# A change to a kernel

A Trainium2 kernel in Tile. Each change is traced through the code before it is run; then its result is given, and at the end why.

## The inputs

From the reference program:

~~~python
D_MODEL = 2048
BATCH = 1
SEQ = 256
DEPTH = 1
S5_WIDTH = D_MODEL // 2
S5_GROUP = 16
S5_GROUPS = S5_WIDTH // S5_GROUP
S5_STATE = 64
S5_DT_MIN = 0.001
S5_DT_MAX = 0.1
DN_HEADS = 8
DN_DK = 128
DN_DV = 128
DN_QK_WIDTH = DN_HEADS * DN_DK
DN_V_WIDTH = DN_HEADS * DN_DV
DN_CONV = 4
DN_CHUNK = 64
DN_DT_MIN = 0.001
DN_DT_MAX = 0.1
FFN_DIM = 5632
FFN_CONV = 3
NORM_EPS = 1e-6
OFF_U = S5_WIDTH
OFF_QKV = OFF_U + 2 * DN_QK_WIDTH + DN_V_WIDTH
OFF_Z = OFF_QKV + DN_V_WIDTH
OFF_BETA = OFF_Z + DN_HEADS
OFF_ALPHA = OFF_BETA + DN_HEADS
OFF_GS = OFF_ALPHA + D_MODEL
N_IN = OFF_GS + D_MODEL
SPLITS = [OFF_U, OFF_QKV, OFF_Z, OFF_BETA, OFF_ALPHA, OFF_GS]
D_MIX = D_MODEL
D_POOL = D_MIX // 2
POOL_WINDOWS = (2, 4, 8, 16)
N_POOL_GROUPS = len(POOL_WINDOWS)
POOL_GROUP_DIM = D_POOL // N_POOL_GROUPS
D_GLA = D_MIX - D_POOL
GLA_HEADS = 4
GLA_DV = D_GLA // GLA_HEADS
GLA_DK_TOTAL = D_GLA // 2
GLA_DK = GLA_DK_TOTAL // GLA_HEADS
GLA_GATE_RANK = 16
CHUNK = 64
D_FF = 5632
def setup_inputs(seed=0):
    out = dict(first_inputs(seed))
    for name, value in second_inputs(seed + 1).items():
        if name != "x":
            out[name + "_2"] = value
    return out
def setup_inputs(seed=0):
    import zlib
    import numpy as np
    out = dict(_drawn_inputs(seed))
    spreads = {}
    factors = {'mix_norm_w': 3.553,
     's5_log_dt': 32.184,
     's5_a_re': 64.0,
     's5_a_im': 32.008,
     's5_b_re': 44.0,
     's5_b_im': 46.04,
     's5_c_re': 44.688,
     's5_c_im': 45.016,
     'dn_norm_w': 7.213,
     'ffn_norm_w': 3.218,
     'ffn1_norm_2': 3.116,
     'b_alpha_2': 8.0,
     'gla_norm_2': 22.491,
     'ffn2_norm_2': 8.0,
     'final_norm_2': 8.491,
     'pool_scale_2': 3.169}
    for name, (base, spread) in spreads.items():
        noise = np.random.default_rng([zlib.crc32(name.encode()), seed]).standard_normal(out[name].shape)
        drawn = base * np.exp(spread * noise) if base else spread * noise
        out[name] = __import__('jax').numpy.asarray(drawn.astype(out[name].dtype))
    for name, factor in factors.items():
        out[name] = (out[name] * factor).astype(out[name].dtype)
    return out
~~~

## The kernel

This version passes the check below. Parts that the changes do not touch are left out, as marked.

~~~python
import itertools
import math
from contextlib import ExitStack
import numpy as np
import concourse.bass as bass
import concourse.tile as tile
from concourse import mybir
from concourse._compat import with_exitstack
F32 = mybir.dt.float32
F32R = mybir.dt.float32r
I32 = mybir.dt.int32
AF = mybir.ActivationFunctionType
ALU = mybir.AluOpType
PSUM = bass.MemoryType.PSUM
P = 128
T = 256
D = 2048
KT = D // P
EPS = 1e-6
HEADS = 8
FT = 44
NS = 32
PC = {}
# ... lines 24 to 32 left out
NPC = _n
CC = {}
# ... lines 35 to 38 left out
NCC = _n
NC1 = P
@with_exitstack
def tile_kernel(ctx: ExitStack, tc: tile.TileContext, A, out):
    nc = tc.nc
    act, dve, pe, pool_e, sp = nc.scalar, nc.vector, nc.tensor, nc.gpsimd, nc.sync
    const = ctx.enter_context(tc.tile_pool(name="const", bufs=1))
    wp = ctx.enter_context(tc.tile_pool(name="wp", bufs=3))
    hp = ctx.enter_context(tc.tile_pool(name="hp", bufs=2))
    xp = ctx.enter_context(tc.tile_pool(name="xp", bufs=1))
    ev = ctx.enter_context(tc.tile_pool(name="ev", bufs=2))
    pg = ctx.enter_context(tc.tile_pool(name="pg", bufs=4, space=PSUM))
    px = ctx.enter_context(tc.tile_pool(name="px", bufs=4, space=PSUM))
    side_full = [False]
    def bank():
        if side_full[0]:
            return pg.tile([P, 512], F32, tag="pt", name="side2")
        return px.tile([P, 512], F32, tag="side", name="side")
    def v3(ap, b):
        return ap.rearrange("p (a b) -> p a b", b=b)
    prm = const.tile([P, NPC], F32, name="prm")
    def quarter(q, name, keep=None):
        t = xp.tile([P, 4, T], F32, tag=f"x{q}", name=f"{name}{q}")
        if keep is not None:
            keep.append(t)
        return [t[:, i, :] for i in range(4)]
    def load_w(src, n=1024):
        raw = wp.tile([P, n], F32, tag="wr", bufs=4, name="wr")
        sp.dma_start(out=raw, in_=src)
        return raw
    x0, xq0 = [], []
    for q in range(4):
        t = xp.tile([P, 4, T], F32, tag=f"x{q}", name=f"x{q}")
        sp.dma_start(out=t, in_=A["x"][q])
        x0 += [t[:, i, :] for i in range(4)]
        xq0.append(t)
        if q == 0:
            sp.dma_start(out=prm[:, :KT], in_=A["prm"][:, :KT])
            raw0 = [load_w(A["w_u"][i]) for i in range(2)]
    sp.dma_start(out=prm[:, KT:], in_=A["prm"][:, KT:])
    def par(name, i=0, n=1):
        o, _ = PC[name]
        return prm[:, o + i : o + i + n]
    ones_mean = const.tile([P, P], F32, name="ones_mean")
    pool_e.memset(ones_mean, 1.0 / D)
    ones = const.tile([P, P], F32, name="ones")
    pool_e.memset(ones, 1.0)
    epst = const.tile([P, 2], F32, name="epst")
    pool_e.memset(epst[:, 0:1], EPS)
    pool_e.memset(epst[:, 1:2], EPS * EPS * P)
    warm = const.tile([P, 2], F32, name="warm")
    act.activation(warm, epst, AF.Sqrt)
    ident = const.tile([P, P], F32, name="ident")
    sp.dma_start(out=ident, in_=A["ident"])
    def split_w(src, n=1024):
        return split_raw(load_w(src, n), n)
    def split_raw(raw, n=1024):
        hi = wp.tile([P, n], F32R, tag="wh", bufs=3, name="wh")
        lo = wp.tile([P, n], F32R, tag="wl", bufs=3, name="wl")
        with tc.high_priority(offset=600):
            act.copy(out=hi, in_=raw)
            dve.tensor_tensor(out=lo, in0=raw, in1=hi.bitcast(F32), op=ALU.subtract)
        return hi, lo
    def split_x(dst, src):
        act.copy(out=dst[:, 0, :], in_=src)
        dve.tensor_tensor(out=dst[:, 1, :], in0=src, in1=dst[:, 0, :].bitcast(F32), op=ALU.subtract)
    def mm3(ps, wh, wl, xt, first, last):
        pe.matmul(ps, wl, xt[:, 0, :], start=first, stop=False)
        pe.matmul(ps, wh, xt[:, 1, :], start=False, stop=False)
        pe.matmul(ps, wh, xt[:, 0, :], start=False, stop=last)
    slices = [0]
    pend = []
    def flush():
        while pend:
            pend.pop(0)()
    def gemm(srcs, xts):
        ps = pg.tile([P, T], F32, tag="pt", name="pt")
        n = len(xts)
        k = 0
        for s in srcs:
            hi, lo = split_w(s)
            h3, l3 = v3(hi, P), v3(lo, P)
            for j in range(8):
                mm3(ps, h3[:, j, :], l3[:, j, :], xts[k], k == 0, k == n - 1)
# ... lines 123 to 126 left out
    def gemm2(srcs, xts):
        ps = pg.tile([P, 2, T], F32, tag="pt", name="pt2")
        n = len(xts)
        k = 0
        for s in srcs:
            hi, lo = s if isinstance(s, tuple) else [v3(a, P) for a in split_w(s)]
            for j in range(min(8, n - k)):
                pe.matmul(ps.rearrange("p a b -> p (a b)"), hi[:, j, :], xts[k].rearrange("p a b -> p (a b)"),
                          start=k == 0, stop=False, skip_group_check=True)
                pe.matmul(ps[:, 0, :], lo[:, j, :], xts[k][:, 0, :], start=False, stop=k == n - 1,
                          skip_group_check=True)
                k += 1
# ... lines 139 to 143 left out
    def gemm_t(srcs, xts):
        pss = []
        for _ in gemm_tg(pss, srcs, xts):
            pass
        return pss
    def gemm_tg(pss, srcs, xts):
        pss += [pg.tile([P, 512], F32, tag="pt", name="ptt") for _ in range(2)]
        n = len(xts)
        k = 0
        for s in srcs:
            hi, lo = (v3(a, 512) for a in split_w(s))
            for j in range(2):
                for t in range(2):
                    sl = slice(P * t, P * t + P)
                    xh, xl = xts[k][:, 0, sl], xts[k][:, 1, sl]
                    pe.matmul(pss[t], xh, hi[:, j, :], start=k == 0, stop=False)
                    pe.matmul(pss[t], xh, lo[:, j, :], start=False, stop=False)
                    pe.matmul(pss[t], xl, hi[:, j, :], start=False, stop=k == n - 1)
                k += 1
                if k == n // 2:
                    flush()
                if slices[0]:
                    pump(slices[0] / 4)
            yield
    def gemm_halves(srcs, xts):
        held = [None] * len(srcs)
        for t in range(2):
            ps = pg.tile([P, 512], F32, tag="pt", name="ptt")
# ... lines 172 to 182 left out
    def low_half(ps, scale=1.0):
        t = ev.tile([P, T], F32, tag="e0", bufs=3, name="lowh")
        act.activation(t, ps[:, 1, :], AF.Copy, scale=scale)
        return t
    def join(o, ps):
        add(o, ps[:, 0, :], low_half(ps))
    def gemm_f32(raws, xs):
        ps = pg.tile([P, T], F32, tag="pt", name="pt")
        for i, raw in enumerate(raws):
            r3 = v3(raw, P)
            for j in range(8):
                k = 8 * i + j
                pe.matmul(ps, r3[:, j, :], xs[k], start=k == 0, stop=k == len(xs) - 1)
        return ps
    def newton(r, s, t):
        dve.reciprocal(out=r, in_=r)
        mul(t, s, r)
        mul(t, t, r)
        ts(t, t, -0.5, ALU.mult, 1.5, ALU.add)
    def rstd_of(ps):
        r = ev.tile([P, T], F32, tag="rstd", bufs=2, name="rstd")
        a = ev.tile([P, T], F32, tag="e0", bufs=3, name="ra")
        b = ev.tile([P, T], F32, tag="e1", bufs=3, name="rb")
        ts(a, ps[:, :T], EPS, ALU.add)
        act.activation(r, ps[:, :T], AF.Sqrt, bias=epst[:, 0:1])
        newton(r, a, b)
        mul(r, r, b)
        return r
    def rstd_cols(nrm, pre=None, half=slice(0, 2)):
        c = ev2.tile([P, 4, 2], F32, tag="rc", bufs=3, name="rc")
# ... lines 213 to 227 left out
    def spread(o):
        rd = ev2.tile([P, 2, P], F32, tag="rdg", bufs=1, name="rdg")
        for t in range(2):
            ts(rd[:, t, :], ident, o[:, t : t + 1], ALU.mult)
        pb = bank()
        pe.matmul(pb[:, :T], ones, rd.rearrange("p a b -> p (a b)"), start=True, stop=True)
        b = ev.tile([P, T], F32, tag="rstd", bufs=2, name="rstd")
        act.copy(out=b, in_=pb[:, :T])
        return b
    class Norm:
        def __init__(self):
            self.ss = None
        def add(self, q, t, xk):
            if self.ss is None:
                self.ss = ev2.tile([P, 4, 2], F32, tag="ss", bufs=3, name="ss")
            junk = ev2.tile([P, 512], F32, tag="sq", bufs=1, name="sq")
            act.activation(junk, xk, AF.Square, accum_out=self.ss[:, q, t : t + 1])
            if (q, t) == (2, 1):
                act.activation(warm, self.ss[:, 2, :], AF.Sqrt)
        def rstd(self):
            return spread(rstd_cols(self))
    def norm_block(k, xk, gain):
        g = par(gain, k)
        h = hp.tile([P, 2, T], F32R, tag=f"h{k}", name=f"h{k}")
        act.activation(h[:, 0, :], xk, AF.Copy, scale=g)
        dve.scalar_tensor_tensor(out=h[:, 1, :], in0=xk, scalar=g, in1=h[:, 0, :].bitcast(F32),
                                 op0=ALU.mult, op1=ALU.subtract)
        return h
    def turn(q, gain, hs):
        for i in range(2):
            pb = v3(bank(), T)
            for j in range(2):
                for t in range(2):
                    f = P * (2 * i + j)
                    pe.transpose(pb[:, j, P * t : P * t + P], xt[q][:, t, f : f + P], ident)
            for j in range(2):
                k = 4 * q + 2 * i + j
                hs[k] = norm_block(k, pb[:, j, :], gain)
    def scratch(i, shape, name):
        return hp.tile(shape, F32, tag=f"h{8 + i}", name=name)
# ... lines 268 to 270 left out
    def pump(n):
        credit[0] += n
        while credit[0] >= 1.0:
            credit[0] -= 1.0
            for lane in lanes:
                while lane:
                    try:
                        next(lane[0])
                        break
                    except StopIteration:
                        lane.pop(0)
    def drain():
        while any(lanes):
            pump(1)
    def mul(o, a, b):
        dve.tensor_tensor(out=o, in0=a, in1=b, op=ALU.mult)
    def add(o, a, b):
        dve.tensor_tensor(out=o, in0=a, in1=b, op=ALU.add)
    def sub(o, a, b):
        dve.tensor_tensor(out=o, in0=a, in1=b, op=ALU.subtract)
    def ts(o, a, s1, op0, s2=None, op1=None):
        if op1 is None:
            dve.tensor_scalar(out=o, in0=a, scalar1=s1, scalar2=None, op0=op0)
        else:
            dve.tensor_scalar(out=o, in0=a, scalar1=s1, scalar2=s2, op0=op0, op1=op1)
    def stt(o, a, s, b, op0, op1):
        dve.scalar_tensor_tensor(out=o, in0=a, scalar=s, in1=b, op0=op0, op1=op1)
    MAGIC = 12582912.0
# ... lines 299 to 321 left out
        act.activation(e, e, AF.Exp, scale=-1.0)
# ... lines 323 to 331 left out
    def wsrc(name, b, n=2):
        return [A[name][n * b + i] for i in range(n)]
    mctx = ExitStack()
    mp = mctx.enter_context(tc.tile_pool(name="mp", bufs=1))
    xg = [scratch(i, [P, 2, T], "xg") for i in range(8)]
    xg = [t[:, i, :] for t in xg for i in range(2)]
    ps = bank()
    for q in range(4):
        sq = [hp.tile([P, 2, T], F32, tag=f"h{2 * q + i}", name="sq0") for i in range(2)]
# ... lines 341 to 347 left out
    u = mp.tile([P, 8, T], F32, tag="g0", name="u")
    nu = 4
    first = [gemm_f32(raw0 if b == 0 else [load_w(s) for s in wsrc("w_u", b)], xg) for b in range(nu)]
# ... lines 351 to 353 left out
    hs = []
    for k in range(KT):
        h = hp.tile([P, 2, T], F32R, tag=f"h{k}", name=f"h{k}")
# ... lines 357 to 359 left out
    def gemm_u():
        for b in range(nu, 8):
            ps = gemm(wsrc("w_u", b), hs)
            act.copy(out=u[:, b, :], in_=ps)
    ys = [None] * 8
    def put_ys(kt):
        y = hp.tile([P, 2, T], F32R, tag=f"h{kt if kt < 4 else kt + 4}", name=f"ys{kt}")
        split_x(y, u[:, kt, :])
        ys[kt] = y
    cst = mctx.enter_context(tc.tile_pool(name="cst", bufs=1))
    cs_t = [cst.tile([P, NC1], F32, name="cs_t")]
    sp.dma_start(out=cs_t[0], in_=A["cst"][:, :NC1])
    def con(name, i=0, n=P):
        o = CC[name][0] + i * P
        return cs_t[0][:, o : o + n] if o < NC1 else cs_t[1][:, o - NC1 : o - NC1 + n]
    ea = cst.tile([P, 8], F32, name="ea")
    s5ctx = ExitStack()
    sp_ = s5ctx.enter_context(tc.tile_pool(name="s5", bufs=2))
    def s5():
# ... lines 379 to 381 left out
        def tmp(dt=F32, w=NS):
            i = cnt[0]
            cnt[0] += 1
            t = pts[i // 12][:, cw * (i % 12) : cw * (i % 12) + w]
            return t if dt is F32 else t.bitcast(dt)
# ... lines 387 to 394 left out
        mag = cst.tile([P, NS], F32, name="mag")
# ... lines 396 to 426 left out
        t1, t2 = tmp(), tmp()
# ... lines 428 to 455 left out
        pw = cst.tile([P, 3, 8, NS], F32, name="pw")
        def unit(l, cc, ss):
            mul(t1, cc, cc)
            mul(t2, ss, ss)
            add(t1, t1, t2)
            ts(t1, t1, -0.5, ALU.mult, 1.5, ALU.add)
            mul(pw[:, 0, l, :], cc, t1)
            mul(pw[:, 1, l, :], ss, t1)
            ts(pw[:, 2, l, :], pw[:, 1, l, :], -1.0, ALU.mult)
# ... lines 465 to 474 left out
        cc_ = mp.tile([P, NS, 2, 32], F32, tag="z", name="cmat")
        sp.dma_start(out=cc_, in_=A["s5_c"])
        w = mp.tile([P, 2, NS, 32], F32, tag="g1", name="wsm")
# ... lines 478 to 505 left out
        for kt in range(8):
            xa = [scratch(j, [P, 2, T], "xa") for j in range(4)]
            xb = [scratch(4 + j, [P, 2, T], "xb") for j in range(4)]
            for j in range(4):
                s_ = 4 * kt + j
                bm = sp_.tile([P, 2, P], F32, tag="bm", bufs=2, name="bm")
# ... lines 512 to 516 left out
                wt = sp_.tile([P, 2, T], F32, tag="wt", name="wt")
                act.copy(out=wt[:, :, 0:32], in_=w[:, :, s_, :])
                for l in range(5, 8):
                    n_ = 1 << l
                    tm = sp_.tile([P, 2, P], F32, tag="tm", name="tm")
# ... lines 522 to 529 left out
                t1, t2 = (hp.tile([P, 2, T], F32, tag=f"h{i}", name="t12") for i in (3 * (j % 2), 1))
# ... lines 531 to 535 left out
                zz = hp.tile([P, 2, T], F32, tag="h2", name="zz")
# ... lines 537 to 545 left out
            cneg = sp_.tile([P, 4, 32], F32, tag="cneg", bufs=1, name="cneg")
# ... lines 547 to 560 left out
    def conv(ps, rstd, taps, n, dst):
        e = ps
        if rstd is not None:
            e = cpool[0].tile([P, T], F32, tag="e3", bufs=2, name="ce")
            join(e, ps)
            mul(e, e, rstd)
        act.activation(dst, e, AF.Copy, scale=taps(n - 1))
        for i in range(1, n):
            stt(dst[:, i:], e[:, : T - i], taps(n - 1 - i), dst[:, i:], ALU.mult, ALU.add)
    slices[0] = 2
    qk, vv = [], []
    for hd in range(HEADS):
        t = mp.tile([P, 2, T], F32, tag=f"qk{hd}", name=f"qk{hd}")
        v = mp.tile([P, T], F32, tag=f"v{hd}", name=f"v{hd}")
# ... lines 575 to 583 left out
    raw = wp.tile([P, KT * 16], F32, tag="wr", bufs=4, name="wba")
    sp.dma_start(out=raw, in_=A["w_ba"])
    bh = wp.tile([P, KT * 16], F32R, tag="wh", bufs=3, name="wbah")
    bl = wp.tile([P, KT * 16], F32R, tag="wl", bufs=3, name="wbal")
    act.copy(out=bh, in_=raw)
    sub(bl, raw, bh.bitcast(F32))
    ps = pg.tile([P, T], F32, tag="pt", name="pt")
    for k in range(KT):
        mm3(ps[:16, :], v3(bh, 16)[:, k, :], v3(bl, 16)[:, k, :], hs[k], k == 0, k == KT - 1)
    ba = cst.tile([16, T], F32, name="ba")
    act.copy(out=ba, in_=ps[:16, :])
    beta = cst.tile([P, 2, 8], F32, name="beta")
    gc = cst.tile([P, 2, 8], F32, name="gc")
    ngc = cst.tile([P, 2, 8], F32, name="ngc")
    negc = cst.tile([P, 2, 8], F32, name="negc")
    etl = cst.tile([P, 8], F32, name="etl")
    def dn_gates():
# ... lines 601 to 604 left out
        sm = cst.tile([P, 6, 2, 8], F32, name="sm")
        act.activation(beta, p3[:, :, 0:8], AF.Sigmoid)
        xa, g = sm[:, 0], sm[:, 1]
        add(xa, p3[:, :, 8:16], par("dt_bias", 0, 8).unsqueeze(1).to_broadcast([P, 2, 8]))
        cnt = [2]
        def tmp():
            cnt[0] += 1
            return sm[:, cnt[0] - 1].rearrange("p a b -> p (a b)")
# ... lines 613 to 629 left out
    def dn_conv(h0):
        for h in range(h0, h0 + 2):
            for part, t in ((0, qk[h][:, 1, :]), (1, qk[h][:, 0, :]), (2, vv[h])):
                b = 3 * h + part
                c = ev.tile([P, T], F32, tag="e1", bufs=3, name="cc")
                conv(t, None, lambda i: par("dn_conv", 4 * b + i), 4, c)
                act.activation(t, c, AF.Silu)
                yield
    lanes[1] += [dn_conv(0), dn_conv(2)]
    br = []
    for q in range(4):
        pss = gemm_t([A["w_gs"][8 * q + i] for i in range(8)], hs)
        br.append(xp.tile([P, 2, 512], F32, tag=f"x{q}", name=f"br{q}"))
        for t in range(2):
            act.activation(br[q][:, t, :], pss[t], AF.Sigmoid)
    zt = mp.tile([P, 8, T], F32, tag="zt", name="zt")
    for m in range(8):
        ps = gemm(wsrc("w_z", m), hs)
        act.activation(zt[:, m, :], ps, AF.Silu)
    gts = {}
    def gate(q):
        pss = gemm_t([A["w_gd"][8 * q + i] for i in range(8)], hs)
        for t in range(2):
            gts[q, t] = hp.tile([P, 512], F32, tag=f"h{(4, 6, 0, 2)[q] + t}", name=f"gd{q}_{t}")
            act.activation(gts[q, t], pss[t], AF.Sigmoid)
    def s5_end():
        drain()
        for kt in range(8):
            put_ys(kt)
# ... lines 659 to 663 left out
    dp = dctx.enter_context(tc.tile_pool(name="dn", bufs=1))
    cs_t.append(dp.tile([P, NCC - NC1], F32, name="cs_d"))
    sp.dma_start(out=cs_t[1], in_=A["cst"][:, NC1:])
    dsc2 = mp.tile([P, 2048], F32, tag="z", name="dsc2")
    ydn = [None] * HEADS
    mean_v = cst.tile([P, P], F32, name="mean_v")
    pool_e.memset(mean_v, 1.0 / P)
    def bc4(a):
        return a.unsqueeze(1).to_broadcast([P, 4, P])
    def dn_pair(h0):
# ... lines 674 to 678 left out
        qg = dp.tile([P, 2, P], F32, tag="qg", bufs=2, name="qg")
        ssk = dp.tile([P, 8, 4], F32, tag="ssk", bufs=2, name="ssk")
        gds = []
        for hh in range(2):
            gd = dp.tile([P, 2, P], F32, tag="gd", bufs=2, name="gd")
# ... lines 684 to 700 left out
        for hh in range(2):
# ... lines 702 to 705 left out
            for t in range(2):
                pe.matmul(kq4[:, t], qk[h][:, 0, P * t : P * t + P], qk[h][:, :, P * t : P * t + P],
                          start=True, stop=True)
                gj = dp.tile([P, P], F32, tag="junk", bufs=1, name="junk")
# ... lines 710 to 741 left out
        act.copy(out=n, in_=p4)
# ... lines 743 to 760 left out
        hd = []
# ... lines 762 to 776 left out
        def heads(mm, use, n=1):
            pu = v3(bank(), P * n)
            for k, z in enumerate(hd):
                mm(pu[:, k, :], *z)
            for k, z in enumerate(hd):
                use(pu[:, k, :], *z)
            return pu
# ... lines 784 to 802 left out
        def out_mm(o, hh, h, q, vt, sq, vn0, s1, v1, vn1):
            pe.matmul(o[:, :P], vn0, at[:, q, :], start=True, stop=True)
            pe.matmul(o[:, P:T], s1, qg[:, hh, :], start=True, stop=False)
            pe.matmul(o[:, P:T], vn1, at[:, q + 1, :], start=False, stop=True)
        def squares(o, hh, h, q, vt, sq, vn0, s1, v1, vn1):
            act.activation(sq[:, 0, :], o, AF.Square)
            act.activation(sq[:, 1, :], qk[h][:, 1, :], AF.Square, scale=P * EPS ** 0.5)
            add(sq[:, 0, :], sq[:, 0, :], sq[:, 1, :])
        po = heads(out_mm, squares, 2)
        yield
        def norm_mm(o, hh, h, q, vt, sq, *_):
            pe.matmul(o, mean_v, sq[:, 0, :], start=True, stop=True)
        def norm_out(o, hh, h, *_):
            r = dp.tile([P, T], F32, tag="rd", bufs=2, name="rd")
            act.activation(r, o, AF.Sqrt, bias=epst[:, 1:2])
            dve.reciprocal(out=r, in_=r)
            mul(r, r, po[:, hh, :])
            stt(zt[:, h, :], r, par("dn_norm"), zt[:, h, :], ALU.mult, ALU.mult)
            y = mp.tile([P, 2, T], F32R, tag=f"qk{h}", name=f"ydn{h}")
            split_x(y, zt[:, h, :])
            ydn[h] = y
        heads(norm_mm, norm_out, 2)
        yield
    dsc = [mp.tile([P, 4, 512], F32, tag=f"g{i}", name=f"dsc{i}") for i in range(2)]
# ... lines 827 to 845 left out
    def turn_mg(q):
        for i in range(2):
            pb = v3(bank(), T)
            for j in range(2):
                for t in range(2):
                    f = P * (2 * i + j)
                    pe.transpose(pb[:, j, P * t : P * t + P], br[q][:, t, f : f + P], ident)
            for j in range(2):
                m = 4 * q + 2 * i + j
                mg[m] = hp.tile([P, 2, T], F32R, tag=f"h{m}", name=f"mg{m}")
                split_x(mg[m], pb[:, j, :])
# ... lines 857 to 861 left out
        pend.append(lambda q=q: turn_mg(q))
    dctx.close()
    mctx.close()
    ev2 = ctx.enter_context(tc.tile_pool(name="ev2", bufs=2))
    def gains(stack, i):
        t = stack.enter_context(tc.tile_pool(name=f"gain{i}", bufs=1)).tile([P, 4, 512], F32, name="gb")
        sp.dma_start(out=t, in_=A["gain"][i])
        return t
    xt = []
    nrm = Norm()
    hs = [None] * KT
    for q in range(4):
        t = xp.tile([P, 2, 512], F32, tag=f"x{q}", name=f"xt{q}")
        sp.dma_start(out=t, in_=A["xt"][q])
        xt.append(t)
    def quarter_done(q, t, ps, scale, fin):
        x = xt[q][:, t, :]
        if scale == 1.0:
            add(x, ps, x)
        else:
            stt(x, ps, scale, x, ALU.mult, ALU.add)
        if fin:
            fin(q, t, x)
    def into_x(src, n, xts, scale=1.0, fin=None, gain=None, hs=None, halves=False):
        for _ in into_xg(src, n, xts, scale, fin, gain, hs, halves):
            pass
    def into_xg(src, n, xts, scale=1.0, fin=None, gain=None, hs=None, halves=False):
        for q in range(4):
            pss = []
            srcs = [src(q, i) for i in range(n)]
            if halves and q == 3:
                pss = gemm_halves(srcs, xts)
            else:
                yield from gemm_tg(pss, srcs, xts)
            for t, ps in enumerate(pss):
                quarter_done(q, t, ps, scale, fin)
            if gain:
                pend.append(lambda q=q: turn(q, gain, hs))
    into_x(lambda q, i: A["w_out"][8 * q + i], 8, mg, fin=nrm.add, gain="ffn_norm", hs=hs)
    def ffn(up, down, hs, rstd, conv_w, scale, fin, gain=None, nxt=None, before_last=None):
        with tc.tile_pool(name="hid", bufs=2) as hd:
            cpool[0] = hd
            late = [rstd]
            def turn_hidden(a, ys):
                for i in range(2):
                    pb = v3(bank(), T)
                    for j in range(2):
                        for t in range(2):
                            f = P * (2 * i + j)
                            pe.transpose(pb[:, j, P * t : P * t + P], a[t][:, f : f + P], ident)
                    y = ys[i]
                    act.copy(out=y[:, :, 0, :], in_=pb)
                    sub(y[:, :, 1, :], pb, y[:, :, 0, :].bitcast(F32))
            ys = [None] * 11
            def new_ys(g):
                ys[g] = [hd.tile([P, 2, 2, T], F32R, tag=f"hid{i}", bufs=3, name=f"hid{g}_{i}") for i in range(2)]
            def plain(g):
                a = [hd.tile([P, 512], F32, tag=f"a{t}", bufs=2, name=f"fa{t}") for t in range(2)]
                pss = []
                yield from gemm_tg(pss, [A[up][16 * g + i] for i in range(8)], hs)
                if g == 0:
                    late[0] = late[0]()
                rc = late[0]
                for t in range(2):
                    act.activation(a[t], pss[t], AF.Silu, scale=rc[:, t : t + 1])
                pss = []
                yield from gemm_tg(pss, [A[up][16 * g + 8 + i] for i in range(8)], hs)
                for t in range(2):
                    stt(a[t], pss[t], rc[:, t : t + 1], a[t], ALU.mult, ALU.mult)
                new_ys(g)
                pend.append(lambda: turn_hidden(a, ys[g]))
                pump(1)
            def down_g(c):
                drain()
                gs = (2 * c - 1, 2 * c) if c else (0,)
                tiles = [y[:, j] for g in gs for y in ys[g] for j in range(2)]
                o = 16 * c - 8 if c else 0
                n = len(tiles) // 2
                last = {"fin": fin, "gain": gain, "hs": nxt, "halves": gain is None} if c == 5 else {}
                yield from into_xg(lambda q, i: A[down][o + n * q + i], n, tiles, scale, **last)
            sx = []
            def x_sums():
                for j in range(8):
                    f = hd.tile([P, 2, T], F32, tag="g", bufs=1, name="xf")
                    s = hd.tile([P, 4, P], F32, tag="w", bufs=1, name="xs")
                    for i in range(2):
                        add(f[:, i, :], hs[j + 8 * i][:, 0, :].bitcast(F32), hs[j + 8 * i][:, 1, :].bitcast(F32))
                    add(s[:, 0, :], f[:, 0, P:], f[:, 1, P:])
                    sub(s[:, 1, :], s[:, 0, :], f[:, 0, :P])
                    sub(s[:, 2, :], f[:, 0, :P], f[:, 0, P:])
                    sub(s[:, 3, :], f[:, 1, :P], s[:, 1, :])
                    e = []
                    for i in range(2):
                        t = hp.tile([P, 2, 2, P], F32R, tag=f"h{j + 8 * i}", name=f"sx{j}_{i}")
                        act.copy(out=t[:, 0], in_=s[:, 2 * i : 2 * i + 2, :])
                        sub(t[:, 1], s[:, 2 * i : 2 * i + 2, :], t[:, 0].bitcast(F32))
                        e += [(t[:, 0, c, :], t[:, 1, c, :]) for c in range(2)]
                    sx.append(e)
                    yield
            def seven(g):
                ps = [px.tile([P, 512], F32, tag="side", name="side7") for _ in range(4)]
                def passes(ps, xa, w, first, last):
                    hi, lo = (v3(a, 512) for a in w)
                    for i in range(2):
                        xh, xl = xa(i)
                        pe.matmul(ps, xh, hi[:, i, :], start=first and i == 0, stop=False, skip_group_check=True)
                        pe.matmul(ps, xh, lo[:, i, :], start=False, stop=False, skip_group_check=True)
                        pe.matmul(ps, xl, hi[:, i, :], start=False, stop=last and i == 1, skip_group_check=True)
                def block(k2, half, tag=None):
                    src = A[up][16 * g + 8 * half + k2]
                    if tag is None:
                        return load_w(src)
                    raw = hd.tile([P, 1024], F32, tag=tag, bufs=2, name="ws")
                    sp.dma_start(out=raw, in_=src)
                    return raw
                def hx(k, t):
                    return hs[k][:, 0, P * t : P * t + P], hs[k][:, 1, P * t : P * t + P]
                t2s = []
                gs = hd.tile([P, 512], F32, tag="g", bufs=1, name="gs")
                w5 = hd.tile([P, 512], F32, tag="w", bufs=1, name="w5")
                for jj in range(4):
                    fl = dict(first=jj == 0, last=jj == 3)
                    b11, b12, b22 = block(jj, 0), block(jj, 1, "ws"), block(4 + jj, 1, "ws")
                    t1, t3 = (hd.tile([P, 1024], F32, tag="tt", bufs=2, name="tt") for _ in range(2))
                    t2 = hd.tile([P, 1024], F32, tag=f"t2_{jj}", bufs=1, name="t2")
                    t2s.append(t2)
                    w1 = split_raw(b11)
                    with tc.high_priority(offset=600):
                        sub(t1, b12, b11)
                        sub(t2, b22, t1)
                        sub(t3, b22, b12)
                    passes(ps[0], lambda i: hx(2 * jj + i, 0), w1, **fl)
                    if jj == 3:
                        act.copy(out=gs, in_=ps[0])
                    yield
                    passes(ps[1], lambda i: sx[2 * jj + i][0], split_raw(t1), **fl)
                    yield
                    passes(ps[2], lambda i: sx[2 * jj + i][1], split_raw(t2), **fl)
                    if jj == 3:
                        add(gs, ps[2], gs)
                        add(w5, ps[1], gs)
                    yield
                    passes(ps[3], lambda i: sx[2 * jj + i][2], split_raw(t3), **fl)
                    if jj == 3:
                        add(w5, ps[3], w5)
                    yield
                for jj in range(4):
                    fl = dict(first=False, last=jj == 3)
                    b21, b22 = block(4 + jj, 0), block(4 + jj, 1, "ws")
                    t4 = hd.tile([P, 1024], F32, tag="tt", bufs=2, name="tt")
                    with tc.high_priority(offset=600):
                        sub(t4, b21, t2s[jj])
                    passes(ps[0], lambda i: hx(8 + 2 * jj + i, 0), split_raw(b21), **fl)
                    yield
                    passes(ps[1], lambda i: sx[2 * jj + i][3], split_raw(b22), **fl)
                    yield
                    passes(ps[3], lambda i: hx(8 + 2 * jj + i, 1), split_raw(t4), **fl)
                    yield
                a = [hd.tile([P, 512], F32, tag=f"a{t}", bufs=2, name=f"fa{t}") for t in range(2)]
                rc = late[0]
                act.activation(a[0], ps[0], AF.Silu, scale=rc[:, 0:1])
                add(a[1], ps[3], gs)
                add(gs, ps[1], gs)
                act.activation(a[1], a[1], AF.Silu, scale=rc[:, 1:2])
                stt(a[0], gs, rc[:, 0:1], a[0], ALU.mult, ALU.mult)
                stt(a[1], w5, rc[:, 1:2], a[1], ALU.mult, ALU.mult)
                yield
                yield
                new_ys(g)
                turn_hidden(a, ys[g])
                yield
            def together(seq, sevens):
                side_full[0] = True
                a, b = (itertools.chain(*s) for s in (seq, sevens))
                for x, y in itertools.zip_longest(a, b):
                    pass
                side_full[0] = False
            def up_group(c):
                tiles = []
                for i in range(max(8 * c - 4, 0), 8 * c + 4):
                    a = ev.tile([P, T], F32, tag="e1", bufs=3, name="fa")
                    b = ev2.tile([P, T], F32, tag="e2", bufs=2, name="fb")
                    pss = [gemm2(wsrc(up, 2 * i + j), hs) for j in range(2)]
                    if i == 0:
                        late[0] = late[0]()
                    rstd = late[0]
                    for j, t in ((0, a), (1, b)):
                        ps = pss[j]
                        conv(ps, rstd, lambda q: par(conv_w, 3 * (2 * i + j) + q), 3, t)
                        if j == 0:
                            act.activation(a, a, AF.Silu)
                    mul(a, a, b)
                    y = hd.tile([P, 2, T], F32R, tag=f"hid{i % 8}", name=f"hid{i}")
                    split_x(y, a)
                    tiles.append(y)
                    pump(1)
                return tiles
            def down_group(c, tiles):
                n = len(tiles) // 2
                o = 16 * c - 8 if c else 0
                last = {"fin": fin, "gain": gain, "hs": nxt, "halves": gain is None} if c == 5 else {}
                into_x(lambda q, i: A[down][o + n * q + i], n, tiles, scale, **last)
            if conv_w is None:
                first_plain = plain(0)
                for _ in range(8):
                    next(first_plain)
                together([first_plain, plain(1), down_g(0), plain(2), down_g(1)], [x_sums(), seven(3), seven(4)])
                for c in range(2, 5):
                    together([down_g(c), plain(2 * c + 2)], [seven(2 * c + 1)])
                if before_last:
                    before_last()
                for _ in down_g(5):
                    pass
                return
# ... lines 1076 to 1086 left out
    def fin1(q, t, x):
        n1.add(q, t, x)
        mul(x, x, gb1[:, q, :])
        n2.add(q, t, x)
    ffn("f_up", "f_down", hs, nrm.rstd, "ffn_conv", 1.0, fin1, "ffn1_norm", h2)
    gstack.close()
    hs = h2
    def late1():
        c1 = rstd_cols(n1)
        c2 = rstd_cols(n2, pre=c1)
        def scale_x():
            for q in range(4):
                for t in range(2):
                    ts(xt[q][:, t, :], xt[q][:, t, :], c1[:, t : t + 1], ALU.mult)
                yield
        side.append(scale_x())
        return c2
    h3 = [None] * KT
    n3, n4, n5 = Norm(), Norm(), Norm()
    ffn("f1_up", "f1_down", hs, late1, None, 0.5, n3.add, "mix_norm_2", h3)
    hs = h3
    m2 = ExitStack()
    gp_ = m2.enter_context(tc.tile_pool(name="gla", bufs=1))
    cst2 = gp_.tile([P, NC2], F32, name="cst2")
    sp.dma_start(out=cst2, in_=A["cst2"])
    wal = gp_.tile([16, 4, P], F32, name="wal")
    sp.dma_start(out=wal, in_=A["w_alpha"])
    wpl = gp_.tile([P, 4, 2, T], F32, name="wpl")
# ... lines 1115 to 1119 left out
    mean_g = gp_.tile([P, P], F32, name="mean_g")
    pool_e.memset(mean_g, 1.0 / 256.0)
    rc = [None]
    gr = gp_.tile([16, T], F32, name="gr")
    def low_rank():
        raw = wp.tile([P, KT * 16], F32, tag="wr", bufs=4, name="wgr")
        sp.dma_start(out=raw, in_=A["w_r"])
        bh = wp.tile([P, KT * 16], F32R, tag="wh", bufs=3, name="wgrh")
        bl = wp.tile([P, KT * 16], F32R, tag="wl", bufs=3, name="wgrl")
        act.copy(out=bh, in_=raw)
        sub(bl, raw, bh.bitcast(F32))
        ps = pg.tile([P, T], F32, tag="pt", name="pt")
        for k in range(KT):
            mm3(ps[:16, :], v3(bh, 16)[:, k, :], v3(bl, 16)[:, k, :], hs[k], k == 0, k == KT - 1)
        mul(gr, ps[:16, :], rm[:16, :])
    def values(h2):
        pss = gemm_t([A["w_v"][8 * h2 + i] for i in range(8)], hs)
        if h2 == 0:
            rc[0] = rstd_cols(n3)
        vs = []
        for t in range(2):
            i = 2 * h2 + t
            v = scratch(4, [P, 512], "gvt") if i == 0 else scratch(5 + i, [P, 512], "gvt") if i < 3 \
                else gp_.tile([P, 512], F32, name="gvt3")
            act.activation(v, pss[t], AF.Copy, scale=rc[0][:, t : t + 1])
            vs.append(v)
        return vs
    def joined(t, ps, scale=1.0):
        join(t, ps)
        if scale == 1.0:
            mul(t, t, rm)
        else:
            stt(t, t, scale, rm, ALU.mult, ALU.mult)
    sg = gp_.tile([P, 8, T], F32, name="sg")
    ymix = [None] * KT
    def gla_head(hd, q, k, vt, vts):
# ... lines 1156 to 1161 left out
        def tmp():
            cnt[0] += 1
            return lg[1][:, cnt[0], :]
# ... lines 1165 to 1170 left out
        bl_ = gp_.tile([P, 8], F32, tag="bl", bufs=2, name="bl")
        ts(bl_[:, 0:4], v3(bc, 64)[:, :, 63], 0.0625, ALU.mult)
        act.activation(bl_[:, 4:8], bl_[:, 0:4], AF.Exp)
        act.activation(qd, bc, AF.Exp, scale=0.0625)
        act.activation(ki, bc, AF.Exp, scale=-0.0625)
# ... lines 1176 to 1182 left out
        qp = gp_.tile([P, 3, P], F32, tag="qp", bufs=2, name="qp")
# ... lines 1184 to 1191 left out
        ktt = gp_.tile([P, 3, P], F32, tag="ktt", bufs=2, name="ktt")
# ... lines 1193 to 1199 left out
        sc = gp_.tile([P, 2, P], F32, tag="sc", bufs=2, name="sc")
# ... lines 1201 to 1203 left out
        st = gp_.tile([P, 3, T], F32, tag="st", bufs=1, name="st")
# ... lines 1205 to 1226 left out
        r = gp_.tile([P, T], F32, tag="rg", bufs=2, name="rg")
# ... lines 1228 to 1237 left out
    for hd in range(4):
        hq = gp_.tile([P, T], F32, name=f"gq{hd}")
        hk = gp_.tile([P, T], F32, name=f"gk{hd}")
        hv = [gp_.tile([P, T], F32, name=f"gv{hd}_{f}") for f in range(2)]
# ... lines 1242 to 1248 left out
    def pool_group(g, up):
        w = 1 << g
        cur = up
        for i in range(g + 1):
            n = 1 << i
            nx = gp_.tile([P, 2, 16 + T], F32, tag="pw", bufs=2, name="pw")
# ... lines 1255 to 1257 left out
        pl = gp_.tile([P, 2, T], F32, tag="pl", bufs=1, name="pl")
# ... lines 1259 to 1261 left out
        for d in range(2):
            for c in range(2):
                pe.matmul(pp[:, d, :], wpl[:, g, c, P * d : P * d + P], pl[:, c, :], start=c == 0, stop=c == 1)
            y = hp.tile([P, 2, T], F32R, tag=f"h{2 * g + d}", name=f"yp{g}_{d}")
# ... lines 1266 to 1269 left out
    for g in range(4):
        up = gp_.tile([P, 2, 16 + T], F32, tag="up", bufs=2, name="up")
# ... lines 1272 to 1282 left out
    for m in range(8):
        y = hp.tile([P, 2, T], F32R, tag=f"h{8 + m}", name=f"yg{m}")
# ... lines 1285 to 1289 left out
    hs = h4
    gb2 = []
    def load_gb2():
        for q in range(4):
            gb2.append(scratch(q, [P, 512], "gb2"))
            sp.dma_start(out=gb2[q], in_=A["gain"][1, :, q])
# ... lines 1296 to 1312 left out
def layout(i):
    f = {k: np.asarray(v) for k, v in i.items()}
    def kn(w):
        k, n = w.shape
        a = w.reshape(k // 1024, 8, P, n // P, P).transpose(3, 0, 2, 1, 4)
        return np.ascontiguousarray(a).reshape(-1, P, 1024)
    def kt(w):
        k, n = w.shape
        a = w.reshape(k // 256, 2, P, n // 512, 512).transpose(3, 0, 2, 1, 4)
        return np.ascontiguousarray(a).reshape(-1, P, 1024)
    def vec(v):
        return v.reshape(-1, P).T
# ... lines 1325 to 1335 left out
    def blocks(w):
        return w.reshape(w.shape[0], -1, P).transpose(2, 1, 0)
    qkv = np.stack([np.arange(P) + P * (h + 8 * part) for h in range(HEADS) for part in range(3)]).reshape(-1)
    F = FT * P
# ... lines 1340 to 1342 left out
    def st(a):
        return a.reshape(NS, 2, 64).transpose(1, 2, 0).reshape(P, NS)
# ... lines 1345 to 1363 left out
    def cols(w, *parts):
        return w[:, np.concatenate([np.arange(a, b) for a, b in parts])]
# ... lines 1366 to 1369 left out
    def narrow(a):
        return np.ascontiguousarray(a.reshape(KT, P, 16).transpose(1, 0, 2)).reshape(P, KT * 16)
# ... lines 1372 to 1376 left out
    o["w_out"] = kt(f["w_out"][0])
    def down(a):
        return np.concatenate([kt(a[: 4 * P])] + [kt(a[4 * P + 1024 * c :][:1024]) for c in range(5)])
    up_t = np.stack([np.arange(512) + 512 * b + F * half for b in range(FT // 4) for half in range(2)]).reshape(-1)
# ... lines 1381 to 1398 left out
def consts2():
    c = np.zeros((P, NC2), np.float32)
    i, j = np.arange(P)[:, None], np.arange(P)[None, :]
    c[:, 0:P] = ((i <= j) & (i // 64 == j // 64)).astype(np.int32).view(np.float32)
    t = np.arange(T)
    c[:, P : P + T] = t % 64 != 0
    for g in range(4):
        c[:, P + T + g * T : P + 2 * T + g * T] = 1.0 / np.minimum(t + 1, 2 << g)
    c[:, P + 5 * T] = np.arange(P) < 64
    c[:, P + 5 * T + 1] = np.arange(P) >= 64
    return c
# ... lines 1410 to 1412 left out
    def put(name, m, k=0):
        c[:, CC[name][0] + k * P : CC[name][0] + (k + 1) * P] = m
# ... lines 1415 to 1423 left out
def kernel(**inputs):
# ... lines 1425 to 1428 left out
    aps = {n[3:]: nc.dram_tensor(n, a.shape, mybir.dt.from_np(a.dtype), kind="ExternalInput").ap()
           for n, a in arrays.items()}
    out = nc.dram_tensor("out", (2, P, D), F32, kind="ExternalOutput").ap()
# ... lines 1432 to 1437 left out
~~~

## The check

Each version is built for the chip and then run in the instruction-level simulator with its race detector on. The run must end, and the outputs must be finite and agree with the reference within bounds. A version can fail by a data race, a semaphore race, a deadlock, NaN or inf, wrong values, a read of memory that it has not written, or a refusal by the build. The simulator fills memory that was never written with NaN and refuses most reads of bytes that still belong to an earlier tile. Tile gives a tile its slot at its first write; tiles of one tag take their slots in the order in which the code first writes them, while other ready work may be reordered; a deadlock over slots is found when the kernel is built.

## Change 1, to the kernel above

~~~diff
--- before.py
+++ after.py
@@ -92,9 +92,10 @@
     sp.dma_start(out=ident, in_=A["ident"])
     def split_w(src, n=1024):
         return split_raw(load_w(src, n), n)
-    def split_raw(raw, n=1024):
-        hi = wp.tile([P, n], F32R, tag="wh", bufs=3, name="wh")
-        lo = wp.tile([P, n], F32R, tag="wl", bufs=3, name="wl")
+    def split_raw(raw, n=1024, to=None):
+        if to is None:
+            to = (wp.tile([P, n], F32R, tag="wh", bufs=3, name="wh"), wp.tile([P, n], F32R, tag="wl", bufs=3, name="wl"))
+        hi, lo = to
         with tc.high_priority(offset=600):
             act.copy(out=hi, in_=raw)
             dve.tensor_tensor(out=lo, in0=raw, in1=hi.bitcast(F32), op=ALU.subtract)
@@ -916,7 +917,7 @@
             def new_ys(g):
                 ys[g] = [hd.tile([P, 2, 2, T], F32R, tag=f"hid{i}", bufs=3, name=f"hid{g}_{i}") for i in range(2)]
             def plain(g):
-                a = [hd.tile([P, 512], F32, tag=f"a{t}", bufs=2, name=f"fa{t}") for t in range(2)]
+                a = [hd.tile([P, 512], F32, tag=f"a{t}", bufs=1, name=f"fa{t}") for t in range(2)]
                 pss = []
                 yield from gemm_tg(pss, [A[up][16 * g + i] for i in range(8)], hs)
                 if g == 0:
@@ -933,12 +934,13 @@
                 pump(1)
             def down_g(c):
                 drain()
-                gs = (2 * c - 1, 2 * c) if c else (0,)
+                gs = (0,) if c == 0 else (10, 9) if c == 5 else (2 * c - 1, 2 * c)
                 tiles = [y[:, j] for g in gs for y in ys[g] for j in range(2)]
                 o = 16 * c - 8 if c else 0
                 n = len(tiles) // 2
+                swap = lambda i: (i + 2) % 4 if c == 5 else i
                 last = {"fin": fin, "gain": gain, "hs": nxt, "halves": gain is None} if c == 5 else {}
-                yield from into_xg(lambda q, i: A[down][o + n * q + i], n, tiles, scale, **last)
+                yield from into_xg(lambda q, i: A[down][o + n * q + swap(i)], n, tiles, scale, **last)
             sx = []
             def x_sums():
                 for j in range(8):
@@ -960,8 +962,9 @@
                     yield
             def seven(g):
                 ps = [px.tile([P, 512], F32, tag="side", name="side7") for _ in range(4)]
-                def passes(ps, xa, w, first, last):
-                    hi, lo = (v3(a, 512) for a in w)
+                def passes(ps, xa, raw, first, last):
+                    to = [hd.tile([P, 1024], F32R, tag=n, bufs=2, name=n) for n in ("sh", "sl")]
+                    hi, lo = (v3(a, 512) for a in split_raw(raw, to=to))
                     for i in range(2):
                         xh, xl = xa(i)
                         pe.matmul(ps, xh, hi[:, i, :], start=first and i == 0, stop=False, skip_group_check=True)
@@ -971,71 +974,79 @@
                     src = A[up][16 * g + 8 * half + k2]
                     if tag is None:
                         return load_w(src)
-                    raw = hd.tile([P, 1024], F32, tag=tag, bufs=2, name="ws")
+                    raw = hd.tile([P, 1024], F32, tag=tag, bufs=3, name="ws")
                     sp.dma_start(out=raw, in_=src)
                     return raw
+                def less(a, b):
+                    t = hd.tile([P, 1024], F32, tag="tt", bufs=2, name="tt")
+                    with tc.high_priority(offset=600):
+                        sub(t, a, b)
+                    return t
                 def hx(k, t):
-                    return hs[k][:, 0, P * t : P * t + P], hs[k][:, 1, P * t : P * t + P]
-                t2s = []
-                gs = hd.tile([P, 512], F32, tag="g", bufs=1, name="gs")
-                w5 = hd.tile([P, 512], F32, tag="w", bufs=1, name="w5")
+                    return lambda i: (hs[k + i][:, 0, P * t : P * t + P], hs[k + i][:, 1, P * t : P * t + P])
+                def sxs(j, c):
+                    return lambda i: sx[j + i][c]
+                gs, w5, w6 = (hd.tile([P, 512], F32, tag=n, bufs=1, name=n) for n in ("g", "w", "w6"))
                 for jj in range(4):
-                    fl = dict(first=jj == 0, last=jj == 3)
-                    b11, b12, b22 = block(jj, 0), block(jj, 1, "ws"), block(4 + jj, 1, "ws")
-                    t1, t3 = (hd.tile([P, 1024], F32, tag="tt", bufs=2, name="tt") for _ in range(2))
-                    t2 = hd.tile([P, 1024], F32, tag=f"t2_{jj}", bufs=1, name="t2")
-                    t2s.append(t2)
-                    w1 = split_raw(b11)
-                    with tc.high_priority(offset=600):
-                        sub(t1, b12, b11)
-                        sub(t2, b22, t1)
-                        sub(t3, b22, b12)
-                    passes(ps[0], lambda i: hx(2 * jj + i, 0), w1, **fl)
+                    j, fl = 2 * jj, dict(first=jj == 0, last=jj == 3)
+                    b11, b12 = block(jj, 0), block(jj, 1, "ws")
+                    t1 = less(b12, b11)
+                    passes(ps[0], hx(j, 0), b11, **fl)
                     if jj == 3:
-                        act.copy(out=gs, in_=ps[0])
+                        act.copy(out=w6, in_=ps[0])
                     yield
-                    passes(ps[1], lambda i: sx[2 * jj + i][0], split_raw(t1), **fl)
+                    b22 = block(4 + jj, 1, "ws")
+                    passes(ps[1], sxs(j, 0), t1, **fl)
+                    if jj == 3:
+                        add(w5, ps[1], w6)
                     yield
-                    passes(ps[2], lambda i: sx[2 * jj + i][1], split_raw(t2), **fl)
+                    b21 = block(4 + jj, 0, "ws")
+                    t2 = less(b22, t1)
+                    passes(ps[2], sxs(j, 1), t2, **fl)
                     if jj == 3:
-                        add(gs, ps[2], gs)
-                        add(w5, ps[1], gs)
+                        add(gs, ps[2], w6)
                     yield
-                    passes(ps[3], lambda i: sx[2 * jj + i][2], split_raw(t3), **fl)
+                    t4 = less(b21, t2)
+                    passes(ps[3], hx(8 + j, 1), t4, **fl)
                     if jj == 3:
-                        add(w5, ps[3], w5)
+                        add(w6, ps[3], w6)
                     yield
                 for jj in range(4):
-                    fl = dict(first=False, last=jj == 3)
-                    b21, b22 = block(4 + jj, 0), block(4 + jj, 1, "ws")
-                    t4 = hd.tile([P, 1024], F32, tag="tt", bufs=2, name="tt")
-                    with tc.high_priority(offset=600):
-                        sub(t4, b21, t2s[jj])
-                    passes(ps[0], lambda i: hx(8 + 2 * jj + i, 0), split_raw(b21), **fl)
+                    j, fl = 2 * jj, dict(first=False, last=jj == 3)
+                    passes(ps[0], hx(8 + j, 0), block(4 + jj, 0, "ws"), **fl)
                     yield
-                    passes(ps[1], lambda i: sx[2 * jj + i][3], split_raw(b22), **fl)
+                    b22 = block(4 + jj, 1, "ws")
+                    passes(ps[1], sxs(j, 3), b22, **fl)
                     yield
-                    passes(ps[3], lambda i: hx(8 + 2 * jj + i, 1), split_raw(t4), **fl)
+                    passes(ps[2], sxs(j, 2), less(b22, block(jj, 1, "ws")), **fl)
                     yield
-                a = [hd.tile([P, 512], F32, tag=f"a{t}", bufs=2, name=f"fa{t}") for t in range(2)]
                 rc = late[0]
-                act.activation(a[0], ps[0], AF.Silu, scale=rc[:, 0:1])
-                add(a[1], ps[3], gs)
+                t = hd.tile([P, 2, 512], F32, tag="tt", bufs=2, name="gates")
+                act.activation(t[:, 0], ps[0], AF.Silu, scale=rc[:, 0:1])
+                add(t[:, 1], ps[2], w6)
+                act.activation(t[:, 1], t[:, 1], AF.Silu, scale=rc[:, 1:2])
                 add(gs, ps[1], gs)
-                act.activation(a[1], a[1], AF.Silu, scale=rc[:, 1:2])
-                stt(a[0], gs, rc[:, 0:1], a[0], ALU.mult, ALU.mult)
-                stt(a[1], w5, rc[:, 1:2], a[1], ALU.mult, ALU.mult)
-                yield
+                add(w5, ps[2], w5)
+                a = gs, w5
+                for i in range(2):
+                    stt(a[i], a[i], rc[:, i : i + 1], t[:, i], ALU.mult, ALU.mult)
                 yield
                 new_ys(g)
-                turn_hidden(a, ys[g])
+                return_turn = lambda: turn_hidden(a, ys[g])
+                if g == 3:
+                    pend.append(return_turn)
+                else:
+                    after.append(return_turn)
                 yield
+            after = []
             def together(seq, sevens):
                 side_full[0] = True
                 a, b = (itertools.chain(*s) for s in (seq, sevens))
                 for x, y in itertools.zip_longest(a, b):
                     pass
                 side_full[0] = False
+                pend.extend(after)
+                after.clear()
             def up_group(c):
                 tiles = []
                 for i in range(max(8 * c - 4, 0), 8 * c + 4):
@@ -1063,11 +1074,11 @@
                 into_x(lambda q, i: A[down][o + n * q + i], n, tiles, scale, **last)
             if conv_w is None:
                 first_plain = plain(0)
-                for _ in range(8):
+                for _ in range(4):
                     next(first_plain)
                 together([first_plain, plain(1), down_g(0), plain(2), down_g(1)], [x_sums(), seven(3), seven(4)])
                 for c in range(2, 5):
-                    together([down_g(c), plain(2 * c + 2)], [seven(2 * c + 1)])
+                    together([plain(2 * c + 2), down_g(c)], [seven(2 * c + 1)])
                 if before_last:
                     before_last()
                 for _ in down_g(5):
~~~

### Trace

1. Hunks in order.
 - `split_raw` takes an optional `to` pair in place of `wh`/`wl` tiles.
 - `plain`: tags `a0`, `a1` go from 2 slots to 1.
 - `down_g`: c == 5 takes groups `(10, 9)`, with sources permuted by `swap`.
 - `passes` splits into new tags `sh`, `sl` (2 slots of 4 KiB each).
 - `ws` goes from 2 to 3 slots; the `t2_*` tags go; `less` writes `tt`.
 - `hx`/`sxs` return functions of `i`; `w6` is new.
 - `seven` moves the T4 product into the first loop (`ps[3]`) and the T3 product into the second (`ps[2]`). The gates use a `tt` tile, and `a = gs, w5`.
 - The turn of a `seven` group is deferred to `pend` (g == 3) or `after`; `together` moves `after` to `pend`.
 - `first_plain` advances 4 steps, not 8; `plain` precedes `down_g` for c = 2..4.

2. Algebra of `seven`. Let a11, a12 be token half 0 with K halves 1 and 2, and a21, a22 the same for token half 1. `x_sums` gives S1=a21+a22, S2=S1−a11, S3=a11−a21, S4=a12−S2.
 - First loop: ps0 = a11·b11, ps1 = S1·(b12−b11), ps2 = S2·t2 with t2 = b22−t1, ps3 = a22·(b21−t2).
 - At jj = 3: w6=ps0; w5=ps1+w6; gs=ps2+w6; then `add(w6, ps[3], w6)`, after both readers of the old w6.
 - Second loop: ps0 gains a12·b21 (`hx(8 + j, 0)`), ps1 gains S4·b22, ps2 gains S3·(b22−b12).
 - End: ps0 is C11; ps2+w6 is C21; ps1+gs is C12; ps2+w5 is C22. These are the Winograd sums, with the sign of T4 flipped and added.
 - Gates: `t[:, 0]` with gs under rc0, `t[:, 1]` with w5 under rc1. Values agree.

3. Accumulation flags. Does the second loop continue correctly in ps[2]? jj = 0, i = 0 has start=True; the second loop has `first=False`. Each tile is a whole 2 KiB bank, so no other group's start clears its bits, and the Trainium skill's PSUM page says a matmul without `first_mm` adds where the bit is set. Mid-group reads of ps0..ps2 are emitted before the second loop's writes, and Tile orders them. Every added vector instruction has at most one PSUM input (`add(t[:, 1], ps[2], w6)`, `add(gs, ps[1], gs)`), as that page requires.

4. Indices. `hx(j, 0)(i)` is hs[2jj+i]; `sxs(j, c)(i)` is sx[2jj+i][c], where `e` is ordered S1..S4. `block(4 + jj, 0)` is b21 and `block(jj, 1)` is b12. All match.

5. Step count. `gemm_tg` yields once per source: `plain` 16, `down_g(0)` 4×2=8, `down_g(1)` 4×4=16. `seven` yields 16+12+1+1=30. Numbering the trips of the first `together`:
 - main: 1–12 rest of plain(0), 13–28 plain(1), 29–36 down_g(0), 37–52 plain(2), 53–68 down_g(1);
 - side: 1–8 `x_sums`, 9–38 seven(3), 39–68 seven(4).

6. Are all hs present when `x_sums` starts after only 4 steps? `if k == n // 2: flush()` with n = 16 fires at k = 8, at the end of source 4 and before its yield. So `turn(3, ...)` has set hs[12..15], with `side_full` still False. `late[0]()` runs at trip 5, long before seven(3) reads `late[0]` at trip 37.

7. Could seven(4) overwrite gs/w5 while turn 3 still needs them (tags `g`, `w` have one slot)? seven(3) appends its turn at trip 38. plain(2) flushes at its fourth source, trip 40. seven(4) first writes w6 at trip 51, w5 at 52, gs at 53. The turn reads come first, so the slots can be released.

8. The `hid` slots (3 per tag), in first-write order:
 - group 0 at trip 16, group 1 at 29, group 3 at 40;
 - group 2 when down_g(1) flushes at k = 4, trip 54, taking group 0's slot, released by down_g(0) at 36.
 
 In down_g(1), tiles 4..7 are group 2 and are read only after that flush. Group 4 waits in `after`, then is turned in plain(6)'s source 4, with groups 1 and 2 finished. At trip 18 of that loop group 6 is turned with 3, 4 alive: three slots. Middle trip c = 3: 5 turned, then 8, with 5, 6 alive. c = 4: 7, then 10, with 7, 8 alive. seven(5)'s gs write at its trip 15 also follows turn 4 at trip 4. No cycle appears.

9. Last group: is ys[9] written before it is read in `down_g(5)`? seven(9) ran `new_ys(9)`; its turn reaches `pend` as `together` ends. Tiles are group 10 first, then 9. Group 10 was turned at trip 18 of c = 4. The flush at k = 4 writes group 9 before k = 4 is multiplied. The weights follow `swap`: 2, 3, 0, 1, two sources per group, so rows match. `gemm_halves` is partly left out; it is reached only at q == 3, after that flush, with the same pairing of `srcs` and `xts`.

10. One slot for `a0`/`a1`: plain(0)'s turn is at trip 16, plain(1)'s write at 21; plain(1)'s turn at 29, plain(2)'s write at 45. plain(2)'s turn is at 54, and plain(6) comes in the next loop. Closed.

11. Slots of `tt`, `ws`, `sh`. t4 takes t1's slot after `less(b22, t1)` and t1's split. The next t1 takes t2's slot after t4 and t2's split. `ws` holds b12, b22, b21, each with its readers emitted before the slot returns. `sh`/`sl` turn over with each `passes`. Code order is itself a feasible order, so slots do not form a cycle.

12. Space. `hd` before: hid 24 + a 8 + g, w 4 + ws 8 + tt 8 + t2 16 = 68 KiB. After: 24+4+6+12+8+16 = 70 KiB, or 71,680 B. Others alive: wp 40,960; hp 65,536; xp 16,384; ev 8,192; ev2 printed tags 5,312; const about 1,600 plus prm (4·NPC). Without prm that is 209,664 B, against roughly 212,992 B usable, so about 3,300 B remain for prm and unseen tags. NPC and `rstd_cols` are left out, so this total cannot be completed; a prm of some 2.3 KB fits.

13. The forecast is a pass. The riskiest new access is the deferred read of gs/w5 from one-slot tags, closed by `if k == n // 2: flush()` ahead of the next `seven`'s writes. The remaining doubt is the narrow space margin, which would show as a build refusal.

Verdict before the run: it passes the check (chance of passing: 77 in 100).

### Result

The version passed the check. It also gave the right result on a Trainium2 chip.

## Why change 1 passed

A near version read memory that it had not written, or went out of bounds:

~~~text
RuntimeError: Attempt to read data for sbuf tensor hid2_0_16747 (id: 2734) accessed memory that's potentially conflicting with
  - hid0_0_15410 (line 918, id: 2462)
~~~

From that version to this one:

~~~diff
--- before.py
+++ after.py
@@ -935,9 +935,9 @@
             def down_g(c):
                 drain()
-                gs = (2 * c, 2 * c - 1) if c else (0,)
+                gs = (0,) if c == 0 else (10, 9) if c == 5 else (2 * c - 1, 2 * c)
                 tiles = [y[:, j] for g in gs for y in ys[g] for j in range(2)]
                 o = 16 * c - 8 if c else 0
                 n = len(tiles) // 2
-                swap = lambda i: (i + 2) % 4 if c else i
+                swap = lambda i: (i + 2) % 4 if c == 5 else i
                 last = {"fin": fin, "gain": gain, "hs": nxt, "halves": gain is None} if c == 5 else {}
                 yield from into_xg(lambda q, i: A[down][o + n * q + swap(i)], n, tiles, scale, **last)
~~~

The order of groups in `down_g` could most easily have broken it. `new_ys(g)` only creates a group's tiles; the bytes are written when `turn_hidden` is flushed. `plain(2)` appends its turn to `pend`, and the next flush is inside `down_g(1)`, in `gemm_tg`: `k += 1`, then `if k == n // 2: flush()`, with n = 8, so after k = 0..3 have been multiplied. With `(2 * c - 1, 2 * c)`, those four reads take group 1, turned during `down_g(0)`; group 2 is read from k = 4 on. For c = 5 the late group is 9, whose turn goes through `after` to `pend` as `together` ends; `(10, 9)` puts it second, and `swap` moves the weight sources with it.

The near version used `(2 * c, 2 * c - 1)` for every c ≥ 1. In `down_g(1)` the first matmuls then read `hid2_0` before its first write. Group 2 is the fourth writer of a three-slot tag, after 0, 1 and 3, so its slot still held group 0: the message names exactly `hid2_0` against `hid0_0`. The rule comes from the message and the stated check: most reads of bytes that still belong to an earlier tile are refused. The changed version also gave the right result on the chip.

The trace in hindsight. The forecast was right. Step 8 decided it with "tiles 4..7 are group 2 and are read only after that flush", and step 9 closed the c = 5 case; the near version's failure confirms that this is the access that mattered. Step 13 ranks the `gs`/`w5` read above it, which is a ranking and not a wrong fact. The recounted trips (38, 40, 51 to 54), the 30 yields of `seven`, and 70 KiB for `hd` hold. Step 12 rested on left-out sizes ("a prm of some 2.3 KB fits" is a guess), and step 11's claim that slots form no cycle was argued only briefly; the result settles both, since the build found space and no deadlock.

To carry over. When tiles are filled by a deferred call that a GEMM flushes halfway through, check for each call which operand group is still pending and that it sits in the second half of the operand list, with the weights permuted alike.
